# A change to a kernel

A Trainium2 kernel in Tile. Each change is traced through the code before it is run; then its result is given, and at the end why.

## The inputs

From the reference program:

~~~python
D_MODEL = 2048
BATCH = 1
SEQ = 128
DEPTH = 1
DEC_BATCH = 1
DEC_SEQ = 512
PAST_LEN = 256
GRID_W = 64
D_MIX = D_MODEL
D_CHUNK = D_MIX // 2
D_SSM = D_MIX - D_CHUNK
CHUNK = 128
CHUNK_HEADS = 8
CHUNK_HEAD_DIM = D_CHUNK // CHUNK_HEADS
SSM_GROUP = 16
N_SSM_GROUPS = D_SSM // SSM_GROUP
SSM_STATE = 64
D_IN = 2 * D_CHUNK + D_SSM
D_FF = 4 * D_MODEL
N_MOD = 6
EPS = 1e-6
DT_MIN = 1e-3
DT_MAX = 1e-1
kernel_name = "hybrid_chunkmlp_s5_prefix_diffusion_step"
_first_inputs = setup_inputs
_narrow_inputs = setup_inputs
~~~

The reference program's inputs, by name, type and shape:

~~~text
x_prompt: float32 [1, 128, 2048]
x_sample: float32 [1, 512, 2048]
state_ssm: float32 [1, 1, 2, 2, 64, 64]
c: float32 [1, 2048]
c_ctx: float32 [2048]
w_ada: float32 [1, 2048, 12288]
b_ada: float32 [1, 12288]
g_pre_mix: float32 [1, 2048]
w_in: float32 [1, 2048, 3072]
chunk_w_s: float32 [1, 8, 128, 128]
chunk_b_s: float32 [1, 8, 128]
chunk_g_v: float32 [1, 1024]
ssm_lam_re: float32 [1, 2, 64, 64]
ssm_lam_im: float32 [1, 2, 64, 64]
ssm_log_dt: float32 [1, 2, 64]
ssm_b_re: float32 [1, 2, 64, 64, 16]
ssm_b_im: float32 [1, 2, 64, 64, 16]
ssm_c_re: float32 [1, 2, 64, 16, 64]
ssm_c_im: float32 [1, 2, 64, 16, 64]
ssm_d: float32 [1, 1024]
w_glu: float32 [1, 1024, 1024]
b_glu: float32 [1, 1024]
g_out_a: float32 [1, 1024]
g_out_b: float32 [1, 1024]
w_out: float32 [1, 2048, 2048]
g_post_mix: float32 [1, 2048]
g_pre_ffn: float32 [1, 2048]
w_ff1: float32 [1, 2048, 8192]
w_ff2: float32 [1, 8192, 2048]
g_post_ffn: float32 [1, 2048]
~~~

## The kernel

This version passes the check below. Parts that the changes do not touch are left out, as marked.

~~~python
import numpy as np
import concourse.bass as bass
from concourse import mybir
F32 = mybir.dt.float32
F32R = mybir.dt.float32r
I32 = mybir.dt.int32
BF16 = mybir.dt.bfloat16
AF = mybir.ActivationFunctionType
OP = mybir.AluOpType
PSUM = bass.MemoryType.PSUM
DRAM = bass.MemoryType.DRAM
D = 2048
NK = D // 128
NT = 640
NTB = 5
DC = 1024
NG = 64
GH = 16
NS = 64
L = 8
NJ = 81
DFF = 8192
NP1 = DFF // 256
NSB = NP1 // 4
EPS = 1e-6
WPRIO = 4000
# ... lines 27 to 29 left out
def build(nc, tc, a, out, tap=None):
    tap = tap or {}
    V = nc.vector
    S = nc.scalar
    G = nc.gpsimd
    T = nc.tensor
    pools = [tc.tile_pool(name="main", bufs=1), tc.tile_pool(name="dram", bufs=1, space=DRAM),
             tc.tile_pool(name="psum", bufs=1, space=PSUM, reuse_waits="tile")]
    main, dr, pp = [p_.__enter__() for p_ in pools]
    frc = tc.tile_pool(name="fr", bufs=1, reuse_waits="tile")
    fr = frc.__enter__()
    def a20(shape, dt, name):
        return fr.tile(shape, dt, name=name, tag="a20", bufs=4)
    def a40(shape, dt, name):
        return fr.tile(shape, dt, name=name, tag="a40", bufs=1)
    def pm(name="pm"):
        return pp.tile([128, 512], F32, name=name, tag="pm", bufs=4)
    def px(name="px"):
        return pp.tile([128, 512], F32, name=name, tag="px", bufs=3)
    def pq(name="pq"):
        return pp.tile([128, 512], F32, name=name, tag="pq", bufs=1)
    def const(name, shape, src, eng=None):
# ... lines 52 to 55 left out
        return dr.tile(shape, F32, name=name)
# ... lines 57 to 64 left out
    x2d = dram("x2d", [NSB, 7, 128, 2, 4, 320])
    cv = const("cv", [128, NK, 2], a["cvec"], nc.sync)
    vec = const("vec", [128, 176], a["vecs"], nc.sync)
    ident = const("ident", [128, 128], a["ident"])
    ones = main.tile([128, 1], F32, name="ones")
# ... lines 70 to 72 left out
    def square_mean(src, acc, pool=main, tag="t25"):
# ... lines 74 to 85 left out
    def rsqrt(dst, ssq, n, scale):
        ms = main.tile([128, n], F32, name="rs_m", tag="rs_m", bufs=2)
        V.tensor_scalar(ms, ssq, scale, EPS, op0=OP.mult, op1=OP.add)
        it = main.tile([128, n], I32, name="rs_i", tag="rs_i", bufs=2)
        V.tensor_scalar(it, ms.bitcast(I32), 1, None, op0=OP.logical_shift_right)
# ... lines 91 to 99 left out
    def rsqrt1(dst, a_, b_):
        t = main.tile([128, 4], F32, name="rs1", tag="rs1", bufs=4)
        ms, mh, y, q = [t[:, i:i + 1] for i in range(4)]
        it = y.bitcast(I32)
        V.tensor_scalar(ms, a_, b_, EPS, op0=OP.add, op1=OP.add)
        V.tensor_scalar(it, ms.bitcast(I32), 1, None, op0=OP.logical_shift_right)
# ... lines 106 to 111 left out
    wcount = {"r": 0, "h": 0, "l": 0}
    def wtile(kind, shape, dt):
        tags = wtags[kind]
        n = wcount[kind]
        wcount[kind] += 1
        tot = sum(b for _, _, b in tags)
        i = n % tot
        for pool, tag, b in tags:
            if i < b:
                return pool.tile(shape, dt, name=f"w{kind}", tag=tag, bufs=b)
            i -= b
    def load_w(src, n1, n2, prio=WPRIO):
        with tc.high_priority(offset=prio):
            raw = wtile("r", [128, n1, n2], F32)
            nc.sync.dma_start(raw, src)
            hi = wtile("h", [128, n1, n2], F32R)
            lo = wtile("l", [128, n1, n2], F32R)
# ... lines 129 to 134 left out
        for i, (st, mv) in enumerate(((hi, ah), (hi, al), (lo, ah))):
# ... lines 136 to 138 left out
    def ws(wv, c0, nk, ah, al, tr=FULL):
        ps = [pm(f"ws{i}") for i in range(len(tr))]
        for k0 in range(0, nk, 8):
            hi, lo = load_w(wv[:, k0:k0 + 8, c0:c0 + 128], 8, 128)
# ... lines 143 to 146 left out
    modF = main.tile([128, 3, NK, 2], F32, name="modF")
# ... lines 148 to 157 left out
    def ada2(mods, ap_):
        for m in mods:
            for c in range(4):
                acc = ap_.tile([128, 512], F32, name="aacc", tag="aacc", bufs=1)
                cs = slice(m * D + c * 512, m * D + (c + 1) * 512)
                p = pq("adaq")
                for q in range(8):
                    w = ap_.tile([128, 2, 512], F32, name="aw", tag="aw", bufs=2)
                    nc.sync.dma_start(w, wada[:, 2 * q:2 * q + 2, cs])
                    ada_mm(p, w, 2 * q)
                    if q % 2:
                        yield
                S.activation(acc, p, AF.Copy)
                p = pq("adap")
                if m > 2:
                    V.tensor_tensor(modF[:, m - 3, c * 4:(c + 1) * 4, :], ada_cols(p, acc),
                                    bada(m)[:, c * 4:(c + 1) * 4].unsqueeze(2).broadcast_to([128, 4, 2]), op=OP.add)
                else:
                    T.matmul(p[0:2, :], sel2, acc, start=True, stop=True)
                    r = ap_.tile([2, 512], F32, name="arow", tag="aw", bufs=2)
                    r2 = ap_.tile([2, 512], F32, name="arow2", tag="aw", bufs=2)
                    nc.sync.dma_start(r, a["b_ada"][m:m + 1, c * 512:(c + 1) * 512].partition_broadcast(2))
                    nc.sync.dma_start(r2, a["g_post"][0:1, c * 512:(c + 1) * 512].partition_broadcast(2))
                    V.tensor_add(r, p[0:2, :], r)
                    V.tensor_mul(r, r, r2)
                    nc.sync.dma_start(gd[:, c * 512:(c + 1) * 512], r)
                if c == 3:
                    ada_done.add(m)
                yield
    bgs = {"it": iter(()), "n": 0}
    ada_done = set()
    def need(*mods):
        while not ada_done.issuperset(mods):
            next(bgs["it"])
    def bg():
        for _ in range(bgs["n"]):
            next(bgs["it"], None)
    p0c = tc.tile_pool(name="p0", bufs=1, reuse_waits="tile")
# ... lines 196 to 200 left out
    for tb in range(NTB):
        src = a["x_prompt"] if tb == 0 else a["x_sample"][(tb - 1) * 128:tb * 128, :]
# ... lines 203 to 211 left out
    diag = main.tile([128, NTB, 128], F32, name="diag", tag="diag")
    for tb in range(NTB):
# ... lines 214 to 226 left out
    def modulate(src, tbs, A_, S_, k, th, tl, act=False):
        t0, t1 = tbs[0] * 128, tbs[-1] * 128 + 128
        f = main.tile([128, NT], F32, name="hf", tag="t25", bufs=2)
        for g0 in range(0, len(tbs), 4) if 0 not in tbs or len(tbs) < 5 else (0, 1):
            grp = tbs[g0:g0 + 4] if not (0 in tbs and len(tbs) == 5) else (tbs[:1], tbs[1:])[g0]
# ... lines 232 to 244 left out
    ALL = list(range(NTB))
# ... lines 246 to 250 left out
    def h_chunk(kc0, nk):
# ... lines 252 to 258 left out
        for m in (1, 0):
# ... lines 260 to 264 left out
            acc = p0.tile([128, w], F32, name="acs", tag="acs", bufs=2)
# ... lines 266 to 268 left out
        for k in range(kc0, kc0 + nk):
            yy, c0 = y[k // 8], (k % 8) * 128
# ... lines 271 to 277 left out
    def u_chunk(kc0, nk):
        kb = slice(kc0, kc0 + nk)
        cpl = 8 // nk
        for cb in range(8):
            if cb % cpl == 0:
                whi, wlo = load_w(w_in[:, kb, 2 * DC + cb * 128:2 * DC + (cb + cpl) * 128], nk, cpl * 128, 0)
            ps = [pm("ub"), pm("ub")]
            for k in range(kc0, kc0 + nk):
                ws_mm(ps, whi, wlo, k, k - kc0, (cb % cpl) * 128, ah, al, k == kc0, k == kc0 + nk - 1, FULL)
            if kc0 + nk < NK:
                for p_, (t0, n) in zip(ps, FULL):
                    dst = uacc[:, cb, t0:t0 + n]
# ... lines 290 to 330 left out
        V.tensor_scalar(t, xc, 1.4426950408889634, MAG, op0=OP.mult, op1=OP.add)
# ... lines 332 to 337 left out
        V.tensor_scalar(i, t.bitcast(I32), 23, None, op0=OP.logical_shift_left)
        V.scalar_tensor_tensor(dst, e, 1.0, i.bitcast(F32), op0=OP.add, op1=OP.mult)
# ... lines 340 to 356 left out
    V.tensor_tensor(wa, wa, w, op=OP.max)
# ... lines 358 to 364 left out
    for lo_, n in ((1, 1), (2, 2), (4, 4)):
        for d in range(2):
# ... lines 367 to 370 left out
            t1 = p0.tile([128, 4, NG], F32, name="pt", tag="acs", bufs=2)
# ... lines 372 to 374 left out
            t2 = p0.tile([128, 4, NG], F32, name="pt", tag="acs", bufs=2)
# ... lines 376 to 396 left out
    pac = tc.tile_pool(name="pa", bufs=1, reuse_waits="tile")
    pa = pac.__enter__()
    pg = tc.tile_pool(name="pg", bufs=1, reuse_waits="tile")
    g_ = pg.__enter__()
    for i, nm in enumerate(("b1", "b2")):
# ... lines 402 to 405 left out
    for s in range(0, 128, 32):
        b1, b2 = g3(btab[:, 0, s * GH:(s + 32) * GH]), g3(btab[:, 1, s * GH:(s + 32) * GH])
        u1 = g_.tile([128, 32, GH], F32, name="u1", tag="go", bufs=4)
        u2 = g_.tile([128, 32, GH], F32, name="u2", tag="go", bufs=4)
        V.tensor_tensor(u1, b2, e_b(ei, s), op=OP.mult)
        V.tensor_tensor(u2, b1, e_b(ei, s), op=OP.mult)
        V.tensor_tensor(b1, b1, e_b(er, s), op=OP.mult)
        V.tensor_add(b1, b1, u1)
        V.tensor_tensor(b2, b2, e_b(er, s), op=OP.mult)
        V.tensor_sub(b2, b2, u2)
    for i, nm in enumerate(("c1", "c2")):
# ... lines 417 to 427 left out
    def gen_unit(u, kp):
        g0 = u * 4
        O = [g_.tile([128, 4, 9, GH], F32, name="O", tag="go", bufs=4) for _ in range(2)]
        for d in range(2):
            s0, st = (0, 1) if d == 0 else (8, -1)
            t2 = g_.tile([128, 4, 9, GH], F32, name="t2", tag="gt2", bufs=4)
            V.tensor_tensor(O[d], ch(ctab, 0, d, g0, 9), pw(Nre, d, g0, s0, st, 9), op=OP.mult)
            G.tensor_tensor(t2, ch(ctab, 1, d, g0, 9), pw(Nim, d, g0, s0, st, 9), op=OP.mult)
            V.tensor_add(O[d], O[d], t2)
            nc.sync.dma_start(od[u][:, d * 512:(d + 1) * 512].rearrange("p (g x) -> p g x", g=4),
                              O[d][:, :, 1 - d:9 - d, :].rearrange("p g s c -> p g (s c)"))
        for g in range(4):
            for d in range(2):
                o = O[0][:, g, 0:8, :] if d == 0 else O[1][:, g, 1:9, :]
                c0 = (u % 2) * 256 + d * 128
                T.matmul(kp[32 * g:32 * g + 32, c0:c0 + 128], mkap(btab, (d * NG + g0 + g) * GH, [[1, 32]]),
# ... lines 444 to 446 left out
        S.activation(ks[:, 7:15, :], pv[:, 0], AF.Copy)
        S.activation(ks[:, 0:7, :], pv[:, 1, 0:7, :], AF.Copy)
        V.tensor_add(ks[:, 7, :], ks[:, 7, :], pv[:, 1, 7, :])
        V.scalar_tensor_tensor(ks[:, 7, :], id16, d16[:, u:u + 1], ks[:, 7, :], op0=OP.mult, op1=OP.add)
        nc.sync.dma_start(kd[u], ks.rearrange("p s c -> p (s c)"))
        St = g_.tile([128, 2, 4, 8, GH], F32, name="St", tag="gs", bufs=2)
        for d in range(2):
            s0, st = (0, 1) if d == 0 else (7, -1)
            t2 = g_.tile([128, 4, 8, GH], F32, name="t3", tag="gt2", bufs=4)
            V.tensor_tensor(St[:, d], ch(btab, 0, d, g0, 8), pw(Nre, d, g0, s0, st, 8), op=OP.mult)
            G.tensor_tensor(t2, ch(btab, 1, d, g0, 8), pw(Nim, d, g0, s0, st, 8), op=OP.mult)
            V.tensor_add(St[:, d], St[:, d], t2)
        SS = g_.tile([128, 2, 512], F32, name="SS", tag="gss", bufs=1)
        for d in range(2):
            p = px("sp")
            for g in range(4):
                T.transpose(p[:, g * 128:(g + 1) * 128], St[:, d, g].rearrange("p s c -> p (s c)"), ident)
            S.activation(SS[:, d, :], p, AF.Copy)
        nc.sync.dma_start(sd[u], SS.rearrange("p d c -> p (d c)"))
    for k in range(16):
        if k % 2 == 0:
            kp = px("kp")
        gen_unit(k, kp)
    pg.__exit__(None, None, None)
    pbc = tc.tile_pool(name="pb", bufs=1, reuse_waits="tile")
    pb = pbc.__enter__()
# ... lines 473 to 478 left out
    JS = NJ + 1
    X = a40([128, 2, NG, JS], F32, "X")
    def u_load(half):
        U = pb.tile([128, HG, NJ], F32, name="U", tag="U", bufs=2)
        for tq in range(8):
            nc.sync.dma_start(U[(7 - tq) * GH:(8 - tq) * GH], udv[tq][:, half * HG:(half + 1) * HG, :])
        return U
    def s5_in(d, Us):
        for g in range(NG):
# ... lines 488 to 490 left out
            if g % 6 == 0:
                n = min(6, NG - g)
                p = px("x1p")
            T.matmul(p[:, (g % 6) * NJ:(g % 6 + 1) * NJ], st_[:, g % 4, :], Us[g // HG][:, g % HG, :], start=True, stop=True)
            if g % 6 == n - 1:
                pv = p[:, 0:n * NJ].rearrange("p (g j) -> p g j", j=NJ)
                dst = X[:, d, g + 1 - n:g + 1, (1 - d):(1 - d) + NJ]
                if g // 6 % 2:
                    V.tensor_copy(dst, pv)
                else:
                    S.activation(dst, pv, AF.Copy)
    def s5_scan():
        Lre, Lim = lam8[:, 0], lam8[:, 1]
        for j in range(64):
            ops = []
            for f0, b0, n, first in ((0, 16, 16, 1), (17, 81, 64, 0)):
                if not first <= j < n:
                    continue
                def slot(f, b, p0=0, p1=128):
                    return mkap(X[p0:p1], f, [[NG * JS + b - f, 2], [JS, NG]])
                pf, pb_ = f0 + j, b0 - j
# ... lines 512 to 514 left out
                ops.append((
# ... lines 516 to 521 left out
            for i in range(5):
                for o in ops:
                    o[i]()
    def s5_out(half, U):
        G0 = half * HG
        for u in range(HG // 4):
            uu = half * 8 + u
            t_ = pb.tile([128, 4, 128], F32, name="t_", tag="so", bufs=6)
            for g in range(4):
                nc.sync.dma_start(t_[:, g, :], bass.AP(tensor=kd.tensor, offset=kd.offset + (uu * 128 + g * 32) * 240,
                                                       ap=[[GH, 8], [240, GH], [1, 128]]))
            o_ = [pb.tile([128, 4, 128], F32, name="o_", tag="so", bufs=6) for _ in range(2)]
            for d in range(2):
                nc.sync.dma_start(o_[d].rearrange("p g c -> p (g c)"), od[uu][:, d * 512:(d + 1) * 512])
            p = px("yp")
            for g in range(4):
# ... lines 538 to 540 left out
                T.matmul(o, t_[:, g, :], U[:, gg, :], start=True, stop=False)
                T.matmul(o, o_[0][:, g, :], X[:, 0, gx, 0:NJ], start=False, stop=False)
                T.matmul(o, o_[1][:, g, :], X[:, 1, gx, 1:1 + NJ], start=False, stop=True)
            S.activation(U[:, u * 4:u * 4 + 4, :], p[:, 0:4 * NJ].rearrange("p (g j) -> p g j", j=NJ), AF.Copy)
        for tq in range(8):
            nc.sync.dma_start(ydv[tq][:, G0:G0 + HG, :], U[tq * GH:(tq + 1) * GH])
    def tok_rms(sq, dst):
        p = px("trms")
        for tb in range(NTB):
            T.matmul(p[:, tb:tb + 1], sq[:, tb * 128:(tb + 1) * 128], ones[:, 0:1], start=True, stop=True)
        s_ = main.tile([128, NTB], F32, name="trs", tag="trs", bufs=2)
        V.tensor_copy(s_, p[:, 0:NTB])
        rsqrt(dst, s_, NTB, 1.0 / DC)
    def split(src, k, g, th, tl):
        S.activation(th[:, k, :], src, AF.Copy, scale=g)
        V.tensor_scalar(src, src, g, None, op0=OP.mult)
        V.tensor_sub(tl[:, k, :], src, th[:, k, :].bitcast(F32))
    vd = dram("vd", [DC, NT])
    yad = dram("yad", [DC, NT])
    vr = main.tile([128, NTB], F32, name="vr")
    ra = main.tile([128, NTB], F32, name="ra")
    sqs = diag.rearrange("p a b -> p (a b)")
    def add_square(h, src):
        if h == 0:
            S.activation(sqs, src, AF.Square)
        else:
# ... lines 567 to 572 stand in the diff
        for n in range(2):
            S.activation(t[:, n * 320:(n + 1) * 320], pv[n][:, :320], AF.Copy)
        nc.sync.dma_start(vd[h * 128:(h + 1) * 128], t)
        add_square(h, t)
    tok_rms(sqs, vr)
    with tc.high_priority(offset=1000):
        Us = [u_load(0), u_load(1)]
        for d in range(2):
            s5_in(d, Us)
        V.memset(X[:, 0, :, 0:1], 0.0)
        V.tensor_copy(X[:, 0, :, 17:18], h0[:, 0, :].unsqueeze(2))
        V.tensor_copy(X[:, 1, :, 81:82], h0[:, 1, :].unsqueeze(2))
        s5_scan()
# ... lines 586 to 592 stand in the diff
        nc.sync.dma_start(wst, a["w_s"][:, h, :])
        bsb = pb.tile([128, 128], F32, name="bsb", tag="bsb", bufs=2)
        nc.sync.dma_start(bsb, a["b_s"][:, hs].partition_broadcast(128))
        vc = main.tile([128, NT], F32, name="vc", tag="t25", bufs=2)
        nc.sync.dma_start(vc, vd[hs])
        vt = main.tile([128, NTB, 128], F32, name="vt", tag="t25", bufs=2)
        for b0, nb in ((0, 4), (4, 1)):
            p = px("vtp")
            for tb in range(nb):
                T.transpose(p[:, tb * 128:(tb + 1) * 128], vc[:, (b0 + tb) * 128:(b0 + tb + 1) * 128], ident)
            V.tensor_tensor(vt[:, b0:b0 + nb, :], p[:, 0:nb * 128].rearrange("p (a b) -> p a b", a=nb),
                            vr[:, b0:b0 + nb].unsqueeze(2).broadcast_to([128, nb, 128]), op=OP.mult)
        zt = main.tile([128, NT], F32, name="zt", tag="t25", bufs=2)
        for b0, nb in ((0, 4), (4, 1)):
            z = px("z")
            for tb in range(nb):
                T.matmul(z[:, tb * 128:(tb + 1) * 128], vt[:, b0 + tb, :], wst, start=True, stop=True)
            V.scalar_tensor_tensor(zt[:, b0 * 128:(b0 + nb) * 128].rearrange("p (a b) -> p a b", a=nb),
                                   z[:, 0:nb * 128].rearrange("p (a b) -> p a b", a=nb),
                                   g_v[:, h:h + 1], mkap(bsb, 0, [[0, nb], [1, 128]]), op0=OP.mult, op1=OP.add)
        pu = ws(w_in, h * 128, NK, ah, al)
        for n in range(2):
            V.tensor_mul(zt[:, n * 320:(n + 1) * 320], zt[:, n * 320:(n + 1) * 320], pu[n][:, :320])
        nc.sync.dma_start(yad[hs], zt)
        add_square(h, zt)
    tok_rms(sqs, ra)
    for half in range(2):
        s5_out(half, Us[half])
    pbc.__exit__(None, None, None)
    yah = a20([128, 8, NT], F32R, "yah")
    yal = a20([128, 8, NT], F32R, "yal")
    for k in range(8):
        ya = main.tile([128, NT], F32, name="ya", tag="t25", bufs=2)
# ... lines 626 to 628 left out
    def as_block(wv, k0, col, xh, xl, evac, tbs=ALL):
        hl = [load_w(wv[:, k0 + 2 * i:k0 + 2 * i + 2, col:col + 512], 2, 512) for i in range(2)]
        for tb in tbs:
            tsl = slice(tb * 128, (tb + 1) * 128)
            p = pm("as")
            for kk in range(4):
                hi, lo = hl[kk // 2]
                for i, (st, mv) in enumerate(((xh(kk), hi), (xh(kk), lo), (xl(kk), hi))):
                    T.matmul(p, st[:, tsl], mv[:, kk % 2, :], start=(kk == 0 and i == 0), stop=(kk == 3 and i == 2))
# ... lines 638 to 640 left out
    pxc = tc.tile_pool(name="pacc", bufs=1, side="right", reuse_waits="tile")
    pacc = pxc.__enter__()
    acc = [pacc.tile([128, NTB, 1024], F32, name=f"acc{h}") for h in range(2)]
    def out_sb(sb, xh, xl, r, tbs=ALL):
        for nb in range(4):
            def evac(tb, p):
                dst = acc[nb // 2][:, tb, (nb % 2) * 512:(nb % 2 + 1) * 512]
                if sb == 0:
                    S.activation(dst, p, AF.Copy, scale=r[:, tb:tb + 1])
                else:
                    V.scalar_tensor_tensor(dst, p, r[:, tb:tb + 1], dst, op0=OP.mult, op1=OP.add)
            as_block(w_out, sb * 4, nb * 512, lambda kk: xh[:, (sb % 2) * 4 + kk, :],
                     lambda kk: xl[:, (sb % 2) * 4 + kk, :], evac, tbs)
    bgs["n"] = 2
    out_sb(0, yah, yal, ra)
    out_sb(1, yah, yal, ra)
    pcc = tc.tile_pool(name="pc", bufs=1, reuse_waits="tile")
    pc = pcc.__enter__()
    yb = a20([128, 8, NT], F32, "yb")
    yb_ = a40([128, 2, 8, NT], F32R, "ybs")
    ybh, ybl = yb_[:, 0], yb_[:, 1]
    K0 = float(np.sqrt(2.0 / np.pi))
    for k in range(8):
        yc = main.tile([128, L, NJ], F32, name="yc", tag="t25", bufs=2)
        nc.sync.dma_start(yc, yd[k * 128:(k + 1) * 128])
        w1 = pc.tile([128, L, NJ], F32, name="w1", tag="t25b", bufs=2)
        S.activation(w1, yc, AF.Square)
        V.tensor_scalar(w1, w1, 0.044715, 1.0, op0=OP.mult, op1=OP.add)
        V.tensor_mul(w1, w1, yc)
        S.activation(w1, w1, AF.Tanh, scale=K0)
        V.tensor_scalar(w1, w1, 1.0, 0.5, op0=OP.add, op1=OP.mult)
        for c0, c1, j0 in ((0, 128, 0), (128, 640, 17)):
            nj = (c1 - c0) // L
            V.tensor_tensor(yb[:, k, c0:c1].rearrange("p (j t) -> p t j", t=L), w1[:, :, j0:j0 + nj],
                            yc[:, :, j0:j0 + nj], op=OP.mult)
        S.activation(ybh[:, k, :], yb[:, k, :], AF.Copy)
        V.tensor_sub(ybl[:, k, :], yb[:, k, :], ybh[:, k, :].bitcast(F32))
    w_glu = kview(a["w_glu"])
    sqb = pc.tile([128, NT], F32, name="sqb", tag="sqb")
    for cb in range(8):
        ps = ws(w_glu, cb * 128, 8, lambda k: ybh[:, k, :], lambda k: ybl[:, k, :])
        sg = main.tile([128, NT], F32, name="sg", tag="t25", bufs=2)
        for n in range(2):
            S.activation(sg[:, n * 320:(n + 1) * 320], ps[n][:, :320], AF.Sigmoid, bias=b_gl[:, cb:cb + 1])
        V.tensor_mul(yb[:, cb, :], yb[:, cb, :], sg)
        if cb == 0:
            S.activation(sqb, yb[:, cb, :], AF.Square)
        else:
            sq = pc.tile([128, NT], F32, name="sq", tag="t25b", bufs=2)
            S.activation(sq, yb[:, cb, :], AF.Square)
            G.tensor_add(sqb, sqb, sq)
    rb = main.tile([128, NTB], F32, name="rb")
    tok_rms(sqb, rb)
    ygh = a20([128, 8, NT], F32R, "ygh")
    ygl = a20([128, 8, NT], F32R, "ygl")
# ... lines 696 to 702 stand in the diff
    nx = [0]
    for v in range(2):
        for h in range(2):
            nc.sync.dma_start(gm(v, h), gd[v:v + 1, h * 1024:(h + 1) * 1024].partition_broadcast(128))
    AF_ = main.tile([128, NK, 2], F32, name="AFm")
    V.tensor_scalar(AF_, modF[:, 1], 1.0, None, op0=OP.add)
    V.tensor_tensor(AF_, AF_, g_pf.unsqueeze(2).broadcast_to([128, NK, 2]), op=OP.mult)
    G1, G2 = ALL[:3], ALL[3:]
    def row_rms(tiles, tbs, then=None):
        n = len(tbs)
        s2 = main.tile([128, n, 2], F32, name="s2", tag="s2", bufs=2)
        for i, tb in enumerate(tbs):
            for h in range(2):
                square_mean(tiles[h][:, tb, :], s2[:, i, h:h + 1])
                if then:
# ... lines 718 to 721 left out
        else:
            s1 = main.tile([128, n], F32, name="s1", tag="s1", bufs=2)
            V.tensor_add(s1, s2[:, :, 0], s2[:, :, 1])
            rsqrt(r, s1, n, 1.0)
        return r
    h2h, h2l = [None, None], [None, None]
    def second_norm(tbs):
        def gate(tb, h):
            t = acc[h][:, tb, :]
            V.tensor_mul(t, t, gm(0 if tb == 0 else 1, h))
        r = row_rms(acc, tbs, gate)
        for i, tb in enumerate(tbs):
            src = a["x_prompt"] if tb == 0 else xd[(tb - 1) * 128:tb * 128, :]
            for h in range(2):
                xt = rows[:, 4 + nx[0] % 4, :]
                nx[0] += 1
                nc.sync.dma_start(xt, src[:, h * 1024:(h + 1) * 1024])
                t = acc[h][:, tb, :]
                V.scalar_tensor_tensor(t, t, r[:, i:i + 1], xt, op0=OP.mult, op1=OP.add)
        for tb in tbs:
            for h in range(2):
                nc.sync.dma_start(x1d[tb * 128:(tb + 1) * 128, h * 1024:(h + 1) * 1024], acc[h][:, tb, :])
        r = row_rms(acc, tbs)
        for i, tb in enumerate(tbs):
            V.tensor_scalar(diag[:, tb, :], ident, r[:, i:i + 1], None, op0=OP.mult)
    def out_b(tbs):
        for nb in range(4):
            ps = [pm("ob") for _ in tbs]
            for k0 in range(0, 8, 2):
                hi, lo = load_w(w_out[:, 8 + k0:10 + k0, nb * 512:(nb + 1) * 512], 2, 512)
                for kk in range(2):
                    for p, tb in zip(ps, tbs):
                        tsl = slice(tb * 128, (tb + 1) * 128)
                        for i, (st, mv) in enumerate(((ygh, hi), (ygh, lo), (ygl, hi))):
                            T.matmul(p, st[:, k0 + kk, tsl], mv[:, kk, :], start=(k0 + kk == 0 and i == 0),
                                     stop=(k0 + kk == 7 and i == 2))
            for p, tb in zip(ps, tbs):
# ... lines 759 to 949 stand in the diff
            else:
                sq = main.tile([128, NT], F32, name="sq", tag="t25", bufs=2)
                S.activation(sq, f, AF.Square)
# ... lines 953 to 985 stand in the diff
    s_ = main.tile([128, NTB], F32, name="trs", tag="trs", bufs=2)
    V.tensor_copy(s_, p[:, 0, 0:NTB])
    r5 = main.tile([128, NTB], F32, name="r5")
    rsqrt(r5, s_, NTB, 1.0 / D)
# ... lines 990 to 1001 stand in the diff
                chunk_g_v, ssm_lam_re, ssm_lam_im, ssm_log_dt, ssm_b_re, ssm_b_im, ssm_c_re, ssm_c_im, ssm_d, w_glu,
                b_glu, g_out_a, g_out_b, w_out, g_post_mix, g_pre_ffn, w_ff1, w_ff2, g_post_ffn):
    f = lambda t: np.asarray(t)
    cols = lambda t: f(t).reshape(-1, 128).T
    r = {}
    r["x_prompt"] = f(x_prompt).reshape(128, D)
    r["x_sample"] = f(x_sample).reshape(512, D)
    r["cvec"] = np.stack([cols(c_ctx), cols(c)], axis=-1)
    r["w_ada"] = f(w_ada)[0]
    r["b_ada"] = f(b_ada)[0].reshape(6, D)
    r["g_post"] = f(g_post_mix)
    r["vecs"] = np.concatenate([cols(t) for t in (b_ada, g_pre_mix, g_pre_ffn, chunk_g_v, g_out_a, g_out_b, b_glu, g_post_ffn)], axis=1)
    r["w_in"], r["w_glu"], r["w_out"] = f(w_in)[0], f(w_glu)[0], f(w_out)[0]
    r["w_ff1"], r["w_ff2"] = f(w_ff1)[0], f(w_ff2)[0]
    r["w_s"] = f(chunk_w_s)[0].transpose(2, 0, 1)
    r["b_s"] = f(chunk_b_s)[0].reshape(1, 1024)
    st = lambda u, v: np.concatenate([u, v], axis=0)
    lr, li = f(ssm_lam_re)[0].reshape(128, NS).T, f(ssm_lam_im)[0].reshape(128, NS).T
    r["lam_re"], r["lam_im"] = st(lr, lr), st(li, li)
# ... lines 1021 to 1023 left out
    r["b1"], r["b2"], r["c1"], r["c2"] = st(br, bi), st(bi, br), st(cr, ci), st(ci, cr)
# ... lines 1025 to 1029 left out
    r["ident"] = np.eye(128, dtype=np.float32)
    r["sel2"] = np.tile(np.eye(32, 2, dtype=np.float32), (4, 1))
    r["sgn"] = np.concatenate([np.ones((64, 1)), -np.ones((64, 1))]).astype(np.float32)
# ... lines 1033 to 1040 left out
def kernel(**inputs):
# ... lines 1042 to 1047 left out
    for name, v in arrs.items():
        arrays[f"in_{name}_dram"] = v
        a[name] = nc.dram_tensor(f"in_{name}_dram", v.shape, mybir.dt.from_np(v.dtype), kind="ExternalInput").ap()
    out = {}
    for i, (name, shape) in enumerate((("y_prompt", (128, D)), ("y_sample", (512, D)), ("state", (128, 2, NG)))):
        out[name] = nc.dram_tensor(f"out_{i}_dram", shape, F32, kind="ExternalOutput").ap()
# ... lines 1054 to 1059 left out
~~~

## The check

Each version is built for the chip and then run in the instruction-level simulator with its race detector on. The run must end, and the outputs must be finite and agree with the reference within bounds. A version can fail by a data race, a semaphore race, a deadlock, NaN or inf, wrong values, a read of memory that it has not written, or a refusal by the build. The simulator fills memory that was never written with NaN and refuses most reads of bytes that still belong to an earlier tile. Tile gives a tile its slot at its first write; tiles of one tag take their slots in the order in which the code first writes them, while other ready work may be reordered; a deadlock over slots is found when the kernel is built.

## Change 1, to the kernel above

~~~diff
--- before.py
+++ after.py
@@ -567,6 +567,7 @@
             sq = main.tile([128, NT], F32, name="sq", tag="t25", bufs=2)
             S.activation(sq, src, AF.Square)
             G.tensor_add(sqs, sqs, sq)
+    bgs["it"], bgs["n"] = ada2((2, 4, 3, 5), pa), 1
     for h in range(8):
         pv = ws(w_in, DC + h * 128, NK, ah, al)
         t = main.tile([128, NT], F32, name="vo", tag="t25", bufs=2)
@@ -586,7 +587,6 @@
         V.tensor_copy(stf[:, 0, :].unsqueeze(2), X[:, 0, :, 16:17])
         V.tensor_copy(stf[:, 1, :].unsqueeze(2), X[:, 1, :, 0:1])
         nc.sync.dma_start(out["state"], stf)
-    bgs["it"], bgs["n"] = ada2((2, 4, 3, 5), pa), 1
     for h in range(8):
         hs = slice(h * 128, (h + 1) * 128)
         wst = pb.tile([128, 128], F32, name="wst", tag="wst", bufs=2)
@@ -696,7 +696,7 @@
     for k in range(8):
         split(yb[:, k, :], k, g_ob[:, k:k + 1], ygh, ygl)
     pcc.__exit__(None, None, None)
-    need(2, 4, 3)
+    need(2, 4, 3, 5)
     bgs["n"] = 0
     rows = a40([128, 8, 1024], F32, "rows")
     gm = lambda v, h: rows[:, 2 * v + h, :]
@@ -759,191 +759,287 @@
                 dst = acc[nb // 2][:, tb, (nb % 2) * 512:(nb % 2 + 1) * 512]
                 V.scalar_tensor_tensor(dst, p, rb[:, tb:tb + 1], dst, op0=OP.mult, op1=OP.add)
     NH = NT // 2
-    def combos(b11, b12, b21, b22, t1, t2, put):
-        put(0, b11)
-        V.tensor_sub(t1, b12, b11)
-        put(1, t1)
-        V.tensor_sub(t2, b22, t1)
-        put(2, t2)
-        put(3, b21)
-        V.tensor_sub(b12, b22, b12)
-        put(4, b12)
-        put(5, b22)
-        V.tensor_sub(b21, b21, t2)
-        put(6, b21)
-    def wload(src, n1, n2):
-        t = wtile("r", [128, n1, n2], F32)
-        nc.sync.dma_start(t, src)
-        return t
-    def wsplit(raw, n1, n2):
-        hi = wtile("h", [128, n1, n2], F32R)
-        lo = wtile("l", [128, n1, n2], F32R)
-        S.activation(hi, raw, AF.Copy)
-        V.tensor_sub(lo, raw, hi.bitcast(F32))
-        return hi, lo
-    def a_operands(blk, n1, n2):
-        with tc.high_priority(offset=WPRIO):
-            a11 = wload(blk(0, 0), n1, n2)
-            yield wsplit(a11, n1, n2)
-        with tc.high_priority(offset=WPRIO):
-            a21 = wload(blk(1, 0), n1, n2)
-            a22 = wload(blk(1, 1), n1, n2)
-            s1 = wtile("r", [128, n1, n2], F32)
-            V.tensor_add(s1, a21, a22)
-            yield wsplit(s1, n1, n2)
-        with tc.high_priority(offset=WPRIO):
-            V.tensor_sub(a21, a11, a21)
-            V.tensor_sub(a11, s1, a11)
-            yield wsplit(a11, n1, n2)
-        with tc.high_priority(offset=WPRIO):
-            a12 = wload(blk(0, 1), n1, n2)
-            yield wsplit(a12, n1, n2)
-        with tc.high_priority(offset=WPRIO):
-            yield wsplit(a21, n1, n2)
-        with tc.high_priority(offset=WPRIO):
-            V.tensor_sub(a12, a12, a11)
-            yield wsplit(a12, n1, n2)
-        with tc.high_priority(offset=WPRIO):
-            yield wsplit(a22, n1, n2)
-    def product(p, hl, xv, nj, c, first):
-        hi, lo = hl
+    P = tc.keep_in_program_order
+    out_b(G1)
+    second_norm(G1)
+    B1 = [None] * 7
+    def btile(i):
+        B1[i] = a20([128, 8, 2, NH], F32R, f"B{i}")
+    def put1(i, j, raw):
+        S.activation(B1[i][:, j, 0, :], raw, AF.Copy)
+        V.tensor_sub(B1[i][:, j, 1, :], raw, B1[i][:, j, 0, :].bitcast(F32))
+    def tblock(k, n, f):
+        p = px("tp")
+        for i, (tb, c0, c1) in enumerate(((0, 0, 128), (1, 0, 128), (2, 0, 64)) if n == 0 else ((2, 64, 128), (3, 0, 128), (4, 0, 128))):
+            o = tb * 128 + c0 - n * NH
+            T.matmul(p[:, o:o + c1 - c0], acc[k // 8][:, tb, (k % 8) * 128:(k % 8 + 1) * 128], diag[:, tb, c0:c1], start=True, stop=True)
+        for c0, c1, v in ((0, 128, 0), (128, NH, 1)) if n == 0 else ((0, NH, 1),):
+            S.activation(f[:, c0:c1], p[:, c0:c1], AF.Identity, scale=AF_[:, k, v:v + 1], bias=modF[:, 0, k, v:v + 1])
+        return f
+    btile(0)
+    btile(3)
+    for k in range(NK):
+        f = main.tile([128, NH], F32, name="hf", tag="t25", bufs=2)
+        put1((0, 3)[k % 2], k // 2, tblock(k, 0, f))
+    out_b(G2)
+    second_norm(G2)
+    pac.__exit__(None, None, None)
+    half = lambda w: w.rearrange("(j t p) c -> t p j c", t=2, p=128)
+    w1v, w2v = half(a["w_ff1"]), half(a["w_ff2"])
+    NU = NP1 + 4 * NSB
+    raws = [{} for _ in range(NU + 1)]
+    hls = {}
+    wcount.update(r=0, h=0, l=0)
+    def wshape(u):
+        return (8, 128) if u < NP1 else (4, 256)
+    def load(u, nm):
+        if u >= NU:
+            return
+        m, k = int(nm[1]) - 1, int(nm[2]) - 1
+        if u < NP1:
+            src = w1v[k][:, :, (2 * u + m) * 128:(2 * u + m + 1) * 128]
+        else:
+            s, g = divmod(u - NP1, 4)
+            src = w2v[k][:, 4 * s:4 * s + 4, 512 * g + 256 * m:512 * g + 256 * m + 256]
+        raws[u][nm] = t = wtile("r", [128, *wshape(u)], F32)
+        P(nc.sync.dma_start(t, src))
+    def sums(u, what):
+        if u >= NU:
+            return
+        r = raws[u]
+        if what == 1:
+            r["s"] = wtile("r", [128, *wshape(u)], F32)
+            P(V.tensor_add(r["s"], r["a21"], r["a22"]))
+        elif what == 2:
+            P(V.tensor_sub(r["s"], r["s"], r["a11"]))
+        elif what == 3:
+            P(V.tensor_sub(r["a21"], r["a11"], r["a21"]))
+        else:
+            P(V.tensor_sub(r["a12"], r["a12"], r["s"]))
+    def split_hi(n):
+        if n < 7 * NU:
+            u, i = divmod(n, 7)
+            raw = raws[u][("a11", "s", "s", "a12", "a21", "a12", "a22")[i]]
+            hls[n] = (wtile("h", [128, *wshape(u)], F32R), wtile("l", [128, *wshape(u)], F32R), raw)
+            P(S.activation(hls[n][0], raw, AF.Copy))
+    def split_lo(n):
+        if n < 7 * NU:
+            hi, lo, raw = hls[n]
+            P(V.tensor_sub(lo, raw, hi.bitcast(F32)))
+    def product(n, p, xv, nj, c, first):
+        hi, lo, _ = hls[n]
         for j in range(nj):
             for i, (st, x) in enumerate(((hi, 0), (hi, 1), (lo, 0))):
-                T.matmul(p, st[:, j, c:c + 128], xv(j, x), start=first and j == 0 and i == 0,
-                         stop=j == nj - 1 and i == 2, skip_group_check=not first)
-    out_b(G1)
-    second_norm(G1)
-    out_b(G2)
-    need(5)
-    second_norm(G2)
-    pac.__exit__(None, None, None)
-    frc.__exit__(None, None, None)
-    fwc = tc.tile_pool(name="fw", bufs=1, reuse_waits="tile")
+                P(T.matmul(p, st[:, j, c:c + 128], xv(j, x), start=first and j == 0 and i == 0,
+                           stop=j == nj - 1 and i == 2, skip_group_check=not first))
+    load(0, "a11")
+    load(0, "a21")
+    split_hi(0)
+    split_lo(0)
+    fcc = tc.tile_pool(name="fc", bufs=1, reuse_waits="tile")
+    fc = fcc.__enter__()
+    btile(1)
+    btile(2)
+    b45 = a40([128, 2, 8, 2, NH], F32R, "B45")
+    B1[4], B1[5] = b45[:, 0], b45[:, 1]
+    B1[6] = fc.tile([128, 8, 2, NH], F32R, name="B6")
+    for j in range(8):
+        f11, f12, f21, f22 = [main.tile([128, NH], F32, name="hf", tag="t25", bufs=2) if i < 2 else
+                              fc.tile([128, NH], F32, name="hg", tag="hg", bufs=2) for i in range(4)]
+        for f, k, n in ((f11, 2 * j, 0), (f12, 2 * j, 1), (f22, 2 * j + 1, 1), (f21, 2 * j + 1, 0)):
+            tblock(k, n, f)
+        V.tensor_sub(f11, f12, f11)
+        put1(1, j, f11)
+        V.tensor_sub(f12, f22, f12)
+        V.tensor_sub(f11, f22, f11)
+        put1(4, j, f12)
+        put1(2, j, f11)
+        put1(5, j, f22)
+        V.tensor_sub(f21, f21, f11)
+        put1(6, j, f21)
+    pxc.__exit__(None, None, None)
+    fwc = tc.tile_pool(name="fw", bufs=1, side="right", reuse_waits="tile")
     fw = fwc.__enter__()
     wtags["r"].append((fw, "wr2", 4))
     wtags["h"].append((fw, "wh2", 1))
     wtags["l"].append((fw, "wl2", 1))
-    fac = tc.tile_pool(name="fa", bufs=1, reuse_waits="tile")
-    fa = fac.__enter__()
-    B1 = [[fa.tile([128, 2, 2, NH], F32R, name=f"B{i}_{q}") for q in range(3)] for i in range(7)]
-    def temps():
-        return [fa.tile([128, NH], F32, name=f"t{i}", tag=f"t{i}", bufs=1) for i in (1, 2)]
-    def ftile():
-        return fa.tile([128, 4, NH], F32, name="F", tag="F", bufs=1)
-    def hpair(j, fs=None):
-        fs = fs or [main.tile([128, NT], F32, name="hf", tag="t25", bufs=2) for _ in range(2)]
-        for k, f in zip((2 * j, 2 * j + 1), fs):
-            for grp in (ALL[:1], ALL[1:]):
-                p = px("tp")
-                for i, tb in enumerate(grp):
-                    T.matmul(p[:, i * 128:(i + 1) * 128], acc[k // 8][:, tb, (k % 8) * 128:(k % 8 + 1) * 128], diag[:, tb, :],
-                             start=True, stop=True)
-                v = 0 if grp[0] == 0 else 1
-                S.activation(f[:, grp[0] * 128:grp[-1] * 128 + 128], p[:, 0:len(grp) * 128], AF.Identity,
-                             scale=AF_[:, k, v:v + 1], bias=modF[:, 0, k, v:v + 1])
-        return fs
-    def put1(j):
-        def put(i, raw):
-            t = B1[i][j // 2]
-            S.activation(t[:, 0, j % 2, :], raw, AF.Copy)
-            V.tensor_sub(t[:, 1, j % 2, :], raw, t[:, 0, j % 2, :].bitcast(F32))
-        return put
-    def pair_combos(j, f0, f1):
-        combos(f0[:, :NH], f0[:, NH:], f1[:, :NH], f1[:, NH:], *temps(), put1(j))
-    for j in range(6):
-        pair_combos(j, *hpair(j))
-    last = [(6, hpair(6))]
-    F = ftile().rearrange("p (k n) c -> p k (n c)", k=2)
-    last.append((7, hpair(7, [F[:, 0], F[:, 1]])))
-    pxc.__exit__(None, None, None)
     fbc = tc.tile_pool(name="fb", bufs=1, side="right", reuse_waits="tile")
     fb = fbc.__enter__()
-    for i in range(7):
-        B1[i].append(fb.tile([128, 2, 2, NH], F32R, name=f"B{i}_3"))
-    for j, f in last:
-        pair_combos(j, *f)
-    half = lambda w: w.rearrange("(j t p) c -> t p j c", t=2, p=128)
-    w1v, w2v = half(a["w_ff1"]), half(a["w_ff2"])
-    def ff1(p):
-        ops = a_operands(lambda m, k: w1v[k][:, :, (2 * p + m) * 128:(2 * p + m + 1) * 128], 8, 128)
-        def prod(bank, i, first):
-            product(bank, next(ops), lambda j, x: B1[i][j // 2][:, x, j % 2, :], 8, 0, first)
-        def keep(bank, name):
-            t = fb.tile([128, NH], F32, name=name)
-            S.activation(t, bank, AF.Copy)
-            return t
-        X, Y, Z = pm("X")[:, :NH], pm("Y")[:, :NH], px("Z")[:, :NH]
-        F = ftile()
-        prod(X, 0, True)
-        p1 = keep(X, "p1")
-        prod(Y, 1, True)
-        p5 = keep(Y, "p5")
-        prod(X, 2, False)
-        u2 = keep(X, "u2")
-        prod(Z, 3, True)
-        V.tensor_add(F[:, 0], Z, p1)
-        prod(X, 4, False)
-        V.tensor_add(F[:, 2], X, p5)
-        prod(Y, 5, False)
-        V.tensor_add(F[:, 1], Y, u2)
-        prod(X, 6, False)
-        S.activation(F[:, 3], X, AF.Relu)
-        S.activation(F[:, 0:3], F[:, 0:3], AF.Relu)
-        S.activation(F, F, AF.Square)
-        def put(i, raw):
-            t = fa.tile([128, 2, NH], F32R, name="hl", tag="hl", bufs=3)
-            S.activation(t[:, 0], raw, AF.Copy)
-            V.tensor_sub(t[:, 1], raw, t[:, 0].bitcast(F32))
-            nc.sync.dma_start(x2d[p // 4, i][:, :, p % 4, :], t.bitcast(F32))
-        combos(F[:, 0], F[:, 1], F[:, 3], F[:, 2], *temps(), put)
-    for p in range(NP1):
-        ff1(p)
-    fbc.__exit__(None, None, None)
-    fac.__exit__(None, None, None)
-    pools.pop().__exit__(None, None, None)
-    f2c = tc.tile_pool(name="f2", bufs=1, reuse_waits="tile")
-    f2 = f2c.__enter__()
-    ppc = tc.tile_pool(name="ps2", bufs=1, space=PSUM, reuse_waits="tile")
-    pp2 = ppc.__enter__()
-    def f10(shape, dt, name):
-        return f2.tile(shape, dt, name=name, tag="f10", bufs=12)
-    def bank2(name):
-        return pp2.tile([128, 2, 512], F32, name=name, tag="bk", bufs=4)
-    def ff2(s, g, B2):
-        ops = a_operands(lambda m, k: w2v[k][:, 4 * s:4 * s + 4, 512 * g + 256 * m:512 * g + 256 * m + 256], 4, 256)
-        def prod(bank, i, first):
-            hl = next(ops)
-            for m in range(2):
-                product(bank[:, m, :NH], hl, lambda j, x: B2[i][:, x, j, :], 4, m * 128, first)
-        def out(m, n, bank, new=False):
-            dst, src = facc[g][:, 2 * m:2 * m + 2, n * NH:(n + 1) * NH], bank[:, :, :NH]
-            if new and s == 0:
-                S.activation(dst, src, AF.Copy)
-            else:
-                V.tensor_add(dst, dst, src)
-        X, Y = bank2("X"), bank2("Y")
-        prod(X, 0, True)
-        out(0, 0, X, True)
-        prod(Y, 1, True)
-        out(1, 1, Y, True)
-        prod(X, 2, False)
-        out(0, 1, X, True)
-        Z = bank2("Z")
-        prod(Z, 3, True)
-        out(0, 0, Z)
-        prod(X, 4, False)
-        out(1, 1, X)
-        prod(Y, 5, False)
-        out(0, 1, Y)
-        prod(X, 6, False)
-        out(1, 0, X, True)
+    load(0, "a22")
+    load(0, "a12")
+    sums(0, 1)
+    split_hi(1)
+    split_lo(1)
+    sums(0, 2)
+    def weights(t):
+        u, i = divmod(t, 7)
+        if i in (0, 2, 3, 5):
+            load(u + 1, {0: "a11", 2: "a21", 3: "a22", 5: "a12"}[i])
+        split_hi(t + 2)
+    def weights_v(t):
+        u, i = divmod(t, 7)
+        if i == 1:
+            sums(u, 3)
+        if i == 2:
+            sums(u, 4)
+        split_lo(t + 2)
+        if i == 5:
+            sums(u + 1, 1)
+        if i == 6:
+            sums(u + 1, 2)
+    Fs = [fb.tile([128, NH], F32, name=f"F{i}") for i in range(4)]
+    F11, F12, F21, F22 = Fs
+    keeps = [fb.tile([128, NH], F32, name=nm) for nm in ("p1", "p5", "u2")]
+    p1, p5, u2 = keeps
+    hlt = {}
+    def hhi(p, i, raw):
+        hlt[i] = t = fb.tile([128, 2, NH], F32R, name="hl", tag="hl", bufs=4)
+        P(S.activation(t[:, 0], raw, AF.Copy))
+    def hlo(p, i, raw):
+        P(V.tensor_sub(hlt[i][:, 1], raw, hlt[i][:, 0].bitcast(F32)))
+    def hst(p, *ids):
+        for i in ids:
+            P(nc.sync.dma_start(x2d[p // 4, i][:, :, p % 4, :], hlt[i].bitcast(F32)))
+    banks = {}
+    def slot1(t):
+        p, i = divmod(t, 7)
+        q = p - 1 if i < 5 else p
+        live = p < NP1
+        tail = q >= 0
+        if live and i == 0:
+            banks[p] = pm("X")[:, :NH], pm("Y")[:, :NH], px("Z")[:, :NH]
+        X, Y, Z = banks.get(p, (None,) * 3)
+        if tail:
+            if i == 1:
+                hst(q, 0, 5)
+            elif i == 2:
+                hst(q, 1)
+            elif i == 4:
+                hst(q, 2, 3)
+            elif i == 5 and p:
+                hst(p - 1, 4, 6)
+        if i == 0 and tail:
+            P(S.activation(F21, banks[q][0], AF.Relu))
+        if live:
+            if i in (1, 2, 3):
+                P(S.activation(keeps[i - 1], (X, Y, X)[i - 1], AF.Copy))
+            elif i == 5:
+                P(V.tensor_add(F22, X, p5))
+            elif i == 6:
+                P(V.tensor_add(F12, Y, u2))
+        weights(t)
+        if tail:
+            if i == 0:
+                P(S.activation(F12, F12, AF.Relu))
+                P(S.activation(F12, F12, AF.Square))
+                P(S.activation(F21, F21, AF.Square))
+                hlo(q, 0, F11)
+                hlo(q, 5, F22)
+                weights_v(t)
+                P(V.tensor_sub(F11, F12, F11))
+            elif i == 1:
+                hhi(q, 1, F11)
+                weights_v(t)
+                hlo(q, 1, F11)
+            elif i == 2:
+                P(V.tensor_sub(F12, F22, F12))
+                weights_v(t)
+                P(V.tensor_sub(F11, F22, F11))
+            elif i == 3:
+                hhi(q, 2, F11)
+                hhi(q, 3, F21)
+                hhi(q, 4, F12)
+                hlo(q, 2, F11)
+                weights_v(t)
+                hlo(q, 3, F21)
+                P(V.tensor_sub(F21, F21, F11))
+            elif i == 4:
+                hhi(q, 6, F21)
+                if live:
+                    P(V.tensor_add(F11, Z, p1))
+                hlo(q, 4, F12)
+                weights_v(t)
+                hlo(q, 6, F21)
+        elif i < 5:
+            if i == 4:
+                P(V.tensor_add(F11, Z, p1))
+            weights_v(t)
+        if i >= 5:
+            weights_v(t)
+            if live:
+                f, c = ((F11, 0), (F22, 5))[i - 5]
+                P(S.activation(f, f, AF.Relu))
+                P(S.activation(f, f, AF.Square))
+                hhi(p, c, f)
+        if live:
+            product(t, (X, Y, X, Z, X, Y, X)[i], lambda j, x: B1[i][:, j, x, :], 8, 0, i in (0, 1, 3))
     gg = main.tile([128, NK, 2], F32, name="gg")
     V.tensor_tensor(gg, modF[:, 2], g_pff.unsqueeze(2).broadcast_to([128, NK, 2]), op=OP.mult)
     x1v = x1d.rearrange("(t p) c -> p t c", p=128)
-    facc, zts, xts = [None] * 4, [], []
+    facc = [None] * 4
+    B2 = {}
+    ps = {}
+    def b2_tile(s, i):
+        wide = range(0, 0) if s % 3 == 0 else range(0, 4) if s % 3 == 1 else range(4, 7)
+        if i in wide:
+            if i == wide[0]:
+                B2[s, "w"] = a40([128, 4, 2, 4, NH], F32R, "B2w")
+            return B2[s, "w"][:, i - wide[0]]
+        if i % 2 == 0:
+            B2[s, "n"] = a20([128, 2, 2, 4, NH], F32R, "B2n")
+        return B2[s, "n"][:, i % 2]
+    def load_b2(s, i):
+        if s < NSB:
+            B2[s, i] = b2_tile(s, i)
+            P(nc.sync.dma_start(B2[s, i].bitcast(F32), x2d[s, i]))
+    def out2(t):
+        if t < 7 * NP1:
+            return
+        u, i = divmod(t, 7)
+        s, g = divmod(u - NP1, 4)
+        bank = banks[u][(0, 1, 0, 2, 0, 1, 0)[i]]
+        m, n = ((0, 0), (1, 1), (0, 1), (0, 0), (1, 1), (0, 1), (1, 0))[i]
+        dst, src = facc[g][:, 2 * m:2 * m + 2, n * NH:(n + 1) * NH], bank[:, :, :NH]
+        if s == 0 and i in (0, 1, 2, 6):
+            P(S.activation(dst, src, AF.Copy))
+        else:
+            P(V.tensor_add(dst, dst, src))
+    def bank2(name):
+        return ps["2"].tile([128, 2, 512], F32, name=name, tag="bk", bufs=3)
+    def slot2(t):
+        u, i = divmod(t, 7)
+        s, g = divmod(u - NP1, 4)
+        if i == 0:
+            b = {}
+            for nm in ("XYZ", "ZXY", "YZX")[(u - NP1) % 3]:
+                b[nm] = bank2(nm)
+            banks[u] = b["X"], b["Y"], b["Z"]
+            if s == 0:
+                pool = ps["f2a"] if g < 2 else ps["f2b"]
+                facc[g] = pool.tile([128, 4, NT], F32, name=f"facc{g}")
+        out2(t - 1)
+        if g == 3:
+            for j in range(7):
+                if b2_slot(s + 1, j) == i:
+                    load_b2(s + 1, j)
+        if t >= 7 * NP1 + 6:
+            weights(t)
+            weights_v(t)
+        bank = banks[u][(0, 1, 0, 2, 0, 1, 0)[i]]
+        for m in range(2):
+            product(t, bank[:, m, :NH], lambda j, x: B2[s, i][:, x, j, :], 4, m * 128, i in (0, 1, 3))
+    def b2_slot(s, j):
+        if s % 3 == 1:
+            return 0 if j < 4 else 2 if j < 6 else 4
+        if s % 3 == 2:
+            return 0 if j < 4 else 4
+        return 0 if j < 4 else 2 if j < 6 else 4
     sqs = main.tile([128, NT], F32, name="sqs", tag="diag")
-    def post(g):
-        for b in range(4):
+    zts, xts = [None] * 4, [None] * 4
+    t10 = {}
+    def post(g, step):
+        if step < 4:
+            b = step
             f, c = facc[g][:, b, :], 4 * g + b
             if c == 0:
                 S.activation(sqs, f, AF.Square)
@@ -953,33 +1049,60 @@
                 V.tensor_add(sqs, sqs, sq)
             for t0, t1, v in ((0, 128, 0), (128, NT, 1)):
                 S.activation(f[:, t0:t1], f[:, t0:t1], AF.Copy, scale=gg[:, c, v:v + 1])
-        zt = f10([128, NTB, 512], F32, "zt") if g < 3 else []
-        for t0 in range(0, NTB, 2):
-            nt = min(2, NTB - t0)
-            p = bank2("zp")
-            for t in range(nt):
-                for b in range(4):
-                    T.transpose(p[:, t, b * 128:(b + 1) * 128], facc[g][:, b, (t0 + t) * 128:(t0 + t + 1) * 128], ident)
+            return
+        z = lambda t: t.rearrange("p a b -> p (a b)").rearrange("p (t c) -> p t c", t=NTB)
+        if step == 4:
+            if g < 2:
+                t10[g] = a20([128, 2, NTB, 512], F32, "zx")
             if g < 3:
-                S.activation(zt[:, t0:t0 + nt, :], p[:, 0:nt, :], AF.Copy)
+                zts[g] = [t10[0][:, 0], z(facc[0]), z(facc[1])][g]
+                xts[g] = t10[0][:, 1] if g == 0 else t10[1][:, g - 1]
+                nc.sync.dma_start(xts[g], x1v[:, :, g * 512:(g + 1) * 512])
             else:
-                zt += [p[:, t, :] for t in range(nt)]
-        x = f10([128, NTB, 512], F32, "xt")
-        nc.sync.dma_start(x, x1v[:, :, g * 512:(g + 1) * 512])
-        zts.append([zt[:, t, :] for t in range(NTB)] if g < 3 else zt)
-        xts.append(x)
-    for s in range(NSB):
-        B2 = []
-        for i in range(7):
-            with tc.high_priority(offset=WPRIO):
-                B2.append(f10([128, 2, 4, NH], F32R, "B2"))
-                nc.sync.dma_start(B2[i].bitcast(F32), x2d[s, i])
-        for g in range(4):
-            if s == 0:
-                facc[g] = f2.tile([128, 4, NT], F32, name=f"facc{g}")
-            ff2(s, g, B2)
-            if s == NSB - 1:
-                post(g)
+                zts[3] = [None] * NTB
+        for tb in ((0, 1), (2, 3, 4))[step - 4]:
+            if g < 3:
+                p = ps["2"].tile([128, 512], F32, name="zp", tag="zp", bufs=2)
+            else:
+                if tb % 2 == 0:
+                    ps["z"] = bank2("zp")
+                p = ps["z"][:, tb % 2]
+            for b in range(4):
+                T.transpose(p[:, b * 128:(b + 1) * 128], facc[g][:, b, tb * 128:(tb + 1) * 128], ident)
+            if g < 3:
+                S.activation(zts[g][:, tb], p, AF.Copy)
+            else:
+                zts[3][tb] = p
+        if g == 2 and step == 5:
+            xts[3] = z(facc[2])
+            nc.sync.dma_start(xts[3], x1v[:, :, 3 * 512:])
+    t1 = 7 * NP1
+    for t in range(t1):
+        if t >= t1 - 5:
+            for j in {t1 - 5: (0, 1), t1 - 3: (2, 3), t1 - 2: (4, 5), t1 - 1: (6,)}.get(t, ()):
+                load_b2(0, j)
+        slot1(t)
+    for t in range(t1, 7 * NU):
+        u, i = divmod(t, 7)
+        if t < t1 + 6:
+            slot1(t)
+            if t == t1:
+                fcc.__exit__(None, None, None)
+                pools.pop().__exit__(None, None, None)
+                for nm, kw in (("2", dict(name="ps2", bufs=1, space=PSUM, reuse_waits="tile")),
+                               ("f2a", dict(name="f2a", bufs=1, reuse_waits="tile"))):
+                    ps[nm + "c"] = tc.tile_pool(**kw)
+                    ps[nm] = ps[nm + "c"].__enter__()
+        if t == t1 + 6:
+            fbc.__exit__(None, None, None)
+            ps["f2bc"] = tc.tile_pool(name="f2b", bufs=1, reuse_waits="tile")
+            ps["f2b"] = ps["f2bc"].__enter__()
+        slot2(t)
+        if u - NP1 > 4 * (NSB - 1) and i:
+            post((u - NP1) % 4 - 1, i - 1)
+    out2(7 * NU - 1)
+    for i in range(6):
+        post(3, i)
     p = bank2("trms")
     for tb in range(NTB):
         T.matmul(p[:, 0, tb:tb + 1], sqs[:, tb * 128:(tb + 1) * 128], ones[:, 0:1], start=True, stop=True)
@@ -990,12 +1113,13 @@
     for tb in range(NTB):
         dst = out["y_prompt"] if tb == 0 else out["y_sample"][(tb - 1) * 128:tb * 128, :]
         for g in range(4):
-            x = xts[g][:, tb, :]
-            V.scalar_tensor_tensor(x, zts[g][tb], r5[:, tb:tb + 1], x, op0=OP.mult, op1=OP.add)
+            x, zt = xts[g][:, tb, :], zts[g][tb] if g == 3 else zts[g][:, tb]
+            V.scalar_tensor_tensor(x, zt, r5[:, tb:tb + 1], x, op0=OP.mult, op1=OP.add)
             nc.sync.dma_start(dst[:, g * 512:(g + 1) * 512], x)
-    ppc.__exit__(None, None, None)
-    f2c.__exit__(None, None, None)
+    for nm in ("f2bc", "f2ac", "2c"):
+        ps[nm].__exit__(None, None, None)
     fwc.__exit__(None, None, None)
+    frc.__exit__(None, None, None)
     for p_ in reversed(pools):
         p_.__exit__(None, None, None)
 def host_arrays(x_prompt, x_sample, state_ssm, c, c_ctx, w_ada, b_ada, g_pre_mix, w_in, chunk_w_s, chunk_b_s,
~~~

### Trace

1. Hunks in the diff's order.
- `bgs["it"], bgs["n"] = ada2((2, 4, 3, 5), pa), 1` moves ahead of the `vd` loop: PSUM tag `pq`, `pa` tags `aacc` and `aw`.
- `need(2, 4, 3)` gains 5, before `rows`.
- The FFN is rewritten. B1 moves to `a20` (4 slots), `a40` and a new pool `fc`. Weights are pipelined per slot, ordered by `P`. `F11` to `F22`, `keeps` and `hl` (4) are in `fb`. B2 is in `a20`/`a40`.
- The second PSUM pool becomes `bk` with `bufs=3` (two banks each) plus `zp` with `bufs=2`. `facc` lives in `f2a`/`f2b`. `post` is cut into six steps, with `zts`/`xts` in reused tiles.
- The tail takes `zts[g][:, tb]` for g < 3 and closes the pools in a new order.

2. The earlier `ada2`. The generator is made after `pac` is entered and yields at most 4·4·5 = 80 times. `need(2, 4, 3, 5)` drains it before `pac.__exit__`. Each `adaq` is copied to `acc` before `adap` is written, so the single `pq` slot has no self-wait. `modF[:, 2]` is complete well before `gg` reads it. What `bg` is called from is left out.

3. B1 slots. Do four `a20` slots suffice while `ygh` and `ygl` are live? B0 and B3 take the two slots whose earlier tiles (`yah`, `yal`, `yb`) are finished. B1 and B2 are first written after `out_b(G2)`, the last reader of `ygh`/`ygl`. [128,8,2,320] fp32 is 20480 bytes, equal to [128,8,640]. `B45` is 40960 against 41984 for `X`, after `rows` is done. This closes.

4. Weight order.
- Unit u splits a11, s, s-a11, a12, a11-a21, a12-s, a22.
- `sums(u+1, 2)` at i=6 follows `split_lo(t + 2)`, which is n = 7(u+1)+1, so the raw sum is read before it is overwritten.
- `sums(u, 3)` at i=1 precedes the split of n=7u+4 at i=2.
- `sums(u, 4)` at i=2 follows both splits of n=7u+3 at i=1 and precedes n=7u+5 at i=3.

First trip: the preamble does splits 0 and 1 and sums 1 and 2, and t=0 does split 2. At the end, `u >= NU` returns. Values agree with the removed `a_operands`. The base bufs of `wtags` are left out, so the ring's exact size cannot be stated.

5. `slot1` values. Product i is read in slot i+1: p1, p5, u2 at i=1, 2, 3; F11 = Z+p1 at 4; F22 = X+p5 at 5; F12 = Y+u2 at 6; F21 = X at the next 0. The `combos` chain is kept: F11 = F12-F11, F12 = F22-F12, F11 = F22-F11, F21 = F21-F11, with ids 1, 4, 2, 6. The new F11 at i=4 comes after `hlo(q, 2, F11)` and the F21 subtraction. No stale read appears.

6. `hl` with 4 slots. The write order is 0, 5, 1, 2, 3, 4, 6. Tiles 3 and 4 take the slots of 0 and 5 (stored at i=1), 6 takes that of 1 (stored at i=2), the next 0 takes that of 2 (stored at i=4), and the next 1 takes that of 4 (stored at i=5). Every store is issued before the ACT write that waits on it. Last trip: p=31 stores 4 and 6 at t1+5, which `t < t1 + 6` still reaches. Closed.

7. B2 rotation.
- s=0: four `a20` tiles at t = 219, 221, 222, 223, needing B1[0] (last used at 217), B1[1] (218), B1[2] (219), B1[3] (220).
- s=1: `a40` plus two `a20`, at i=2 and i=4 of g=3, after products 0–1 and 2–3.
- s=2: two `a20` at i=0, from the slots that s=0 freed and s=1 left unused; `a40` at i=4, after its i=3 use.
- s=3: two at i=0 from the slots of s=1, then two from those of s=2.
- s=7 is like s=1, leaving two `a20` slots for the two `zx` tiles of 20480 bytes.

All close.

8. SBUF. `fc` is 20480+2560 = 23040 and `fb` is 7·1280+4·2560 = 19200, together 42240. They are followed by `f2a`+`f2b` = 40960. With `fr` 123904 and `fw` 24576 the peak above `main` is 190720, against 188416 before. The size of `main` depends on lines left out, so the total cannot be formed.

9. PSUM of the second phase: 3·2 + 2 = 8 banks, the whole memory; the Trainium skill's PSUM page gives 8 banks per partition. In the product loop X, Y and Z of a unit take three `bk` slots. The next X takes Z's slot, freed by `out2` after product 3; the next Y takes Y's, freed after product 5; the next Z takes X's, freed after product 6. Each evacuation is ahead of the waiting matmul in the code, so steady state closes.

10. The end of `post`. For g=3, steps 4 and 5 run `if tb % 2 == 0: ps["z"] = bank2("zp")` for tb = 0 to 4. That makes three tiles: A (tb 0, 1), B (tb 2, 3), C (tb 4). `zts[3][tb] = p` keeps them in PSUM; no copy is made for g=3. By then the last unit's X, Y and Z are evacuated through `out2(7 * NU - 1)`, so A, B and C can take all three slots.

11. The next unchanged line is `p = bank2("trms")`. Does a slot remain? `bank2` now says `tag="bk", bufs=3`; the removed version had `bufs=4`, exactly 3 + 1. `trms` is a fourth live tile. It is first written by `T.matmul(p[:, 0, tb:tb + 1], sqs...)`, which waits for A, B or C to be released.

12. Who releases A? Its last reader is `V.scalar_tensor_tensor(x, zt, r5[:, tb:tb + 1], x, ...)` with `zt = zts[3][tb]`. That needs `r5`, from `rsqrt(r5, s_, NTB, 1.0 / D)`, with `s_` copied out of the `trms` bank. B and C have the same reader. The cycle is: trms matmul → release of A/B/C → final scale → r5 → trms matmul.

13. Could `trms` be first written before C and escape? Tiles of one tag are first written in code order, and C's transposes are coded in `post(3, 5)`, ahead of `trms`. The two `zp` slots belong to another tag. No escape remains.

14. Remaining place: `zts[1] = z(facc[0])` and `xts[3] = z(facc[2])` overwrite `facc` only after their transposes in `post(0)` and `post(2)`. 4·640 = 5·512, so the view fits.

15. Weighing: the arithmetic, the SBUF rings and the DRAM staging close. The `bk` shortage is certain on every schedule and does not depend on an unseen line. The forecast is a slot deadlock at `trms`, found when the kernel is built. An SBUF refusal is possible but not shown.

Verdict before the run: it deadlocks (chance of passing: 4 in 100).

### Result

The version deadlocked.

~~~text
DeadlockException: Deadlock detected!
Tile trms_25196 (needed by I-25197, InstMatmult from kernel.py::1108) is waiting for a slot of tag 'bk' of pool 'ps2' (bufs=3); all of that tag's slots are held by zp_25173, zp_25182, zp_25191.
If the tiles on a line above must be live at the same time, raise bufs= for their tag or give some of them another tag.
  line 1178, in kernel: with tile.TileContext(nc, schedule_with_timeline_sim=True) as tc:
~~~

## Trying a fix

Steps 11 to 13 found this fault. `zp_25173`, `zp_25182` and `zp_25191` hold all three slots of tag 'bk' (bufs=3) in pool 'ps2', and `trms_25196` needs a fourth. The repair must give `trms` a slot that does not wait for `r5`; tag `zp` has two.

~~~diff
--- before.py
+++ after.py
@@ -1104,9 +1104,9 @@
     for i in range(6):
         post(3, i)
-    p = bank2("trms")
+    p = ps["2"].tile([128, 512], F32, name="trms", tag="zp", bufs=2)
     for tb in range(NTB):
-        T.matmul(p[:, 0, tb:tb + 1], sqs[:, tb * 128:(tb + 1) * 128], ones[:, 0:1], start=True, stop=True)
+        T.matmul(p[:, tb:tb + 1], sqs[:, tb * 128:(tb + 1) * 128], ones[:, 0:1], start=True, stop=True)
     s_ = main.tile([128, NTB], F32, name="trs", tag="trs", bufs=2)
-    V.tensor_copy(s_, p[:, 0, 0:NTB])
+    V.tensor_copy(s_, p[:, 0:NTB])
     r5 = main.tile([128, NTB], F32, name="r5")
     rsqrt(r5, s_, NTB, 1.0 / D)
~~~

The `zp` tiles of g < 3 are copied to SBUF by `S.activation(zts[g][:, tb], p, AF.Copy)`, so their slots fall free without `r5`. The three `bk` tiles then stay live until the final scale. PSUM remains at 3·2 + 2 = 8 banks, and the five matmuls write separate columns of one bank. The remaining risk is a fault in the rewritten slots or pools that the deadlock hid; it weighs little. Chance of passing: 88 in 100.

The patched version passed the check.

The run confirms that the three-line patch removes the slot deadlock and that the check finds no other fault in the version; it was not run on a chip. The patch cures the fault. It adds no copy and gives up no part of the change, and `bk` stays at `bufs=3`. The three edits were run together, so none is proven alone, though the two index edits only follow the new 2-D shape. No other printed place needs the same repair.

## Why change 1 failed

The rule comes from the message: a tile waits for a slot of its tag while all slots of that tag are held. It closes into a deadlock when the holders' last reader, here the final `V.scalar_tensor_tensor` with `r5`, depends on the waiting tile.

The removed code kept the same three unevacuated `zp` tiles live, and its `bufs=4` left a fourth `bk` slot for `trms`. Lowering the count took that slot away.

On a chip. The build stops while the instructions are being ordered, so no program exists and nothing reaches a chip.

The trace in hindsight. The forecast was right. Steps 10 to 13 decided it, and they hold: three tiles kept in PSUM, a fourth request to the same tag, the cycle, and first writes in code order.

Steps 4 and 8 left open what the left-out lines decide (the base `wtags`, the size of `main`). The patched version's pass shows that, for the check, the ring suffices and the memory fits.

To carry over. When a tag's `bufs` is lowered, in PSUM or in SBUF, count the tiles of that tag still live wherever its next tile is first written, the kernel's tail included. If they hold every slot, check whether the next tile must be written before any of them can be released.
